# Hybrid block with stick-breaking attention, spatial gating and gated output projection

A Trainium2 kernel in Tile, and a series of changes to it. Each change is traced through the code, then its result is given.

The kernel normalises `x`, projects it through groups of seven Strassen-style products, runs stick-breaking attention and a spatial gating branch, and merges both through gated up-projections and `w_out`. Most operands are split into a high `F32R` part and a low remainder, and the matmuls accumulate in PSUM tiles tagged `X`, `Y`, `Z`, `z` and `o`. Apart from the filling of a few constants, each operation is first recorded as a `Task` by `Plan.add`, which derives `deps` from overlapping boxes of the same buffer. `issue()` then replays all tasks against modelled costs, slot counts and per-tag turns, and emits the instructions in the order in which that replay starts them. Intermediate results such as `kq_hi`, `za`, `gates` and `u` pass through DRAM tiles, and Tile supplies the waits between engines and DMAs.

## The inputs

The reference program's inputs, by name, type and shape:

~~~text
x: float32 [1, 1024, 1024]
norm_g: float32 [1, 1024]
w_in: float32 [1, 1024, 5632]
sgu_ln_g: float32 [1, 8, 64]
sgu_ln_b: float32 [1, 8, 64]
w_spatial: float32 [1, 8, 128, 128]
b_spatial: float32 [1, 8, 128]
w_up_a: float32 [1, 512, 1024]
w_up_b: float32 [1, 512, 1024]
w_out: float32 [1, 1024, 1024]
final_norm_g: float32 [1024]
~~~

## The kernel

This version passes the check below.

~~~python
import heapq
import math
from contextlib import ExitStack
import concourse.bass as bass
import concourse.tile as tile
from concourse import mybir
from concourse.masks import make_identity
from concourse._compat import with_exitstack
F32 = mybir.dt.float32
F32R = mybir.dt.float32r
AF = mybir.ActivationFunctionType
ALU = mybir.AluOpType
AX = mybir.AxisListType
P = 128
S = 1024
D = 1024
KT = 8
EPS = 1e-6
GELU_C = 0.044715
GELU_S = 1.5957691216057308
LAT = 0.7
SCAN = 2.0
class Buf:
    def __init__(self, plan, tag, shape, dt):
        self.plan, self.tag, self.shape, self.dt = plan, tag, tuple(shape), dt
        self.order = None
        self.psum = tag in plan.psum_tags
        self.touched = []
        self.left = 0
        self.held = tag not in plan.slots
        self.tile = None
    def __getitem__(self, idx):
        return View(self, idx if isinstance(idx, tuple) else (idx,))
    @property
    def all(self):
        return View(self, ())
    def ap(self):
        if self.tile is None:
            self.tile = self.plan.make_tile(self)
        return self.tile
class View:
    def __init__(self, buf, idx, post=None):
        self.buf, self.idx, self.post = buf, idx, post
        box = []
        for d, size in enumerate(buf.shape):
            i = idx[d] if d < len(idx) else slice(None)
            if isinstance(i, int):
                box.append((i, i + 1))
            else:
                box.append(i.indices(size)[:2])
        self.box = ((0, 1),) if buf.psum else tuple(box)
        self.n = math.prod(b - a for a, b in box[1:])
    def map(self, fn):
        prev = self.post
        v = View(self.buf, self.idx, (lambda a: fn(prev(a))) if prev else fn)
        return v
    def f32(self):
        return self.map(lambda a: a.bitcast(F32))
    def ap(self):
        a = self.buf.ap()
        if self.idx:
            a = a[self.idx]
        return self.post(a) if self.post else a
def raw_words(v):
    return v.ap().bitcast(F32) if v.buf.dt == F32R else v.ap()
class Task:
    __slots__ = ("eng", "cost", "fn", "bufs", "deps", "users", "idx", "prio", "tail", "waiting", "ready", "end")
class Plan:
    def __init__(self, tc, make_tile, slots, psum_tags):
        self.tc, self.nc, self.make_tile = tc, tc.nc, make_tile
        self.slots, self.psum_tags = dict(slots), psum_tags
        self.tag_count = {}
        self.tasks = []
        self.offset = 0
    def buf(self, tag, shape=(P, 512), dt=F32):
        return Buf(self, tag, shape, dt)
    def add(self, eng, cost, fn, out, ins, tail=0.0):
        t = Task()
        t.eng, t.cost, t.fn, t.tail = eng, cost, fn, tail
        t.idx = len(self.tasks)
        t.prio = t.idx + (self.offset if eng != "PE" else 0)
        t.deps, t.users, t.bufs = set(), [], []
        for v, write in [(v, True) for v in out] + [(v, False) for v in ins]:
            b = v.buf
            for box, w, other in b.touched:
                if (w or write) and other is not t and all(a < d and c < e for (a, e), (c, d) in zip(box, v.box)):
                    t.deps.add(other)
            b.touched.append((v.box, write, t))
            if b.order is None:
                b.order = self.tag_count.get(b.tag, 0)
                self.tag_count[b.tag] = b.order + 1
            if b not in t.bufs:
                t.bufs.append(b)
                b.left += 1
        for o in t.deps:
            o.users.append(t)
        self.tasks.append(t)
    def mm(self, out, lhsT, rhs, start, stop, **kw):
        self.add("PE", max(0.109, rhs.n * 0.000417 + 0.0135),
                 lambda: self.nc.tensor.matmul(out.ap(), lhsT=lhsT.ap(), rhs=rhs.ap(), start=start, stop=stop, **kw),
                 [out], [lhsT, rhs])
    def transpose(self, out, in_, ident):
        self.add("PE", 0.109, lambda: self.nc.tensor.transpose(out=out.ap(), in_=in_.ap(), identity=ident.ap()),
                 [out], [in_, ident])
    def act(self, out, in_, func, scale=1.0, accum=None):
        cost = in_.n * 0.000833 + (0.165 if in_.buf.psum else 0.2) + (0.19 if accum is not None else 0)
        ins, outs = [in_], [out] + ([accum] if accum is not None else [])
        if isinstance(scale, View):
            ins.append(scale)
            cost += 0.093
        def fn():
            kw = {"accum_out": accum.ap()} if accum is not None else {}
            sc = scale.ap() if isinstance(scale, View) else scale
            return self.nc.scalar.activation(out=out.ap(), in_=in_.ap(), func=func, scale=sc, **kw)
        self.add("ACT", cost, fn, outs, ins)
    def act_add(self, out, in_, col, scale=1.0):
        self.add("ACT", in_.n * 0.000833 + 0.25,
                 lambda: self.nc.scalar.activation(out=out.ap(), in_=in_.ap(), func=AF.Identity, bias=col.ap(),
                                                   scale=scale),
                 [out], [in_, col])
    def copy(self, out, in_):
        self.add("ACT", in_.n * 0.000833 + (0.165 if in_.buf.psum else 0.2),
                 lambda: self.nc.scalar.copy(out=out.ap(), in_=in_.ap()), [out], [in_])
    def copy2x(self, out, in_):
        self.add("DVE", in_.n * (0.001042 if in_.buf.psum else 0.00052) + 0.15,
                 lambda: self.nc.vector.tensor_copy(out.ap(), in_.ap()), [out], [in_])
    def tt(self, out, in0, in1, op, eng="DVE"):
        e = self.nc.vector if eng == "DVE" else self.nc.gpsimd
        near = in0.buf.psum or in1.buf.psum
        cost = out.n * (0.001042 if near else 0.00135) + 0.15 if eng == "DVE" else out.n * 0.00252 + 0.24
        self.add(eng, cost, lambda: e.tensor_tensor(out=out.ap(), in0=in0.ap(), in1=in1.ap(), op=op),
                 [out], [in0, in1])
    def stt(self, out, in0, scalar, in1, op0, op1):
        ins = [in0, in1] + ([scalar] if isinstance(scalar, View) else [])
        self.add("DVE", out.n * 0.001042 + 0.2,
                 lambda: self.nc.vector.scalar_tensor_tensor(
                     out=out.ap(), in0=in0.ap(), scalar=scalar.ap() if isinstance(scalar, View) else scalar,
                     in1=in1.ap(), op0=op0, op1=op1), [out], ins)
    def ts(self, out, in0, s1, s2, op0, op1=None, eng="DVE"):
        e = self.nc.vector if eng == "DVE" else self.nc.gpsimd
        cost = out.n * 0.00052 + 0.15 if eng == "DVE" else 0.2
        kw = {"op1": op1} if op1 is not None else {}
        self.add(eng, cost, lambda: e.tensor_scalar(out=out.ap(), in0=in0.ap(), scalar1=s1, scalar2=s2, op0=op0,
                                                    **kw), [out], [in0])
    def reduce(self, out, in_):
        self.add("DVE", in_.n * 0.001042 + 0.15,
                 lambda: self.nc.vector.tensor_reduce(out=out.ap(), in_=in_.ap(), axis=AX.X, op=ALU.add),
                 [out], [in_])
    def scan_mult(self, out, in_, init=None):
        self.add("DVE", in_.n * 0.00255 + 0.14,
                 lambda: self.nc.vector.tensor_tensor_scan(out.ap(), in_.ap(), in_.ap(),
                                                           1.0 if init is None else init.ap(), op0=ALU.mult,
                                                           op1=ALU.bypass),
                 [out], [in_] + ([] if init is None else [init]))
    def scan(self, out, in_, floor, init):
        self.add("DVE", in_.n * 0.00255 + 0.14,
                 lambda: self.nc.vector.tensor_tensor_scan(out.ap(), in_.ap(), floor.ap(), init, op0=ALU.mult,
                                                           op1=ALU.max), [out], [in_, floor])
    def move(self, out, in_):
        self.add("POOL", 0.15, lambda: self.nc.gpsimd.tensor_copy(out.ap(), in_.ap()), [out], [in_])
    def causal(self, v, fill):
        self.add("POOL", 0.6,
                 lambda: self.nc.gpsimd.affine_select(out=v.ap(), in_=v.ap(), pattern=[[-1, P]],
                                                      compare_op=ALU.is_gt, fill=fill, base=0,
                                                      channel_multiplier=1), [v], [v])
    def rsqrt(self, out, in_, nhalf):
        self.tt(out, in_, nhalf, ALU.pow, eng="POOL")
        self.tasks[-1].cost = 0.3 + 0.165 * out.n
    def hi_lo(self, hi, lo, src, eng="DVE"):
        self.copy(hi, src)
        self.tt(lo, src, hi.f32(), ALU.subtract, eng=eng)
    def load(self, out, dram, queue=None):
        q = queue or self.nc.sync
        rows = out.box[0][1] - out.box[0][0]
        view = isinstance(dram, View)
        self.add("DMA", out.n * rows * 4 / 360e3 + 0.02,
                 lambda: q.dma_start(out=raw_words(out), in_=dram.ap() if view else dram), [out], [dram] if view else [],
                 tail=2.0)
    def store(self, dram, in_, queue=None):
        q = queue or self.nc.sync
        view = isinstance(dram, View)
        self.add("DMA", in_.n * P * 4 / 360e3 + 0.02,
                 lambda: q.dma_start(out=dram.ap() if view else dram, in_=raw_words(in_)), [dram] if view else [], [in_],
                 tail=2.0)
    def issue(self):
        now, seq = 0.0, 0
        events = []
        ready = {}
        busy = {}
        turn = {}
        free = dict(self.slots)
        order = []
        for t in self.tasks:
            t.waiting, t.ready = len(t.deps), 0.0
            busy.setdefault(t.eng, 0.0)
            ready.setdefault(t.eng, [])
            if not t.deps:
                heapq.heappush(ready[t.eng], (t.prio, t.idx, t))
        def can_start(t):
            need = {}
            for b in t.bufs:
                if not b.held:
                    need.setdefault(b.tag, []).append(b.order)
            for tag, orders in need.items():
                nxt = turn.get(tag, 0)
                if free[tag] < len(orders) or sorted(orders) != list(range(nxt, nxt + len(orders))):
                    return False
            return True
        done = 0
        while done < len(self.tasks):
            started = False
            for eng, heap in ready.items():
                if busy[eng] > now + 1e-9:
                    continue
                skipped = []
                pick = None
                while heap:
                    item = heapq.heappop(heap)
                    if can_start(item[2]):
                        pick = item[2]
                        break
                    skipped.append(item)
                for item in skipped:
                    heapq.heappush(heap, item)
                if pick is None:
                    continue
                for b in pick.bufs:
                    if not b.held:
                        b.held = True
                        free[b.tag] -= 1
                        turn[b.tag] = turn.get(b.tag, 0) + 1
                order.append(pick)
                pick.end = now + pick.cost
                busy[eng] = pick.end
                seq += 1
                heapq.heappush(events, (pick.end, seq, 0, pick))
                done += 1
                started = True
            if started:
                continue
            if not events:
                stuck = [(t.idx, t.eng, [(b.tag, b.order, b.held, turn.get(b.tag, 0), free[b.tag]) for b in t.bufs])
                         for h in ready.values() for _, _, t in sorted(h)[:4]]
                raise RuntimeError(f"no operation can start: {stuck[:12]}")
            now = events[0][0]
            while events and events[0][0] <= now + 1e-9:
                _, _, kind, t = heapq.heappop(events)
                if kind == 1:
                    heapq.heappush(ready[t.eng], (t.prio, t.idx, t))
                elif kind == 2:
                    free[t] += 1
                elif kind == 0:
                    for u in t.users:
                        lag = t.tail if t.eng == "DMA" else 0.0 if u.eng == t.eng else LAT
                        u.ready = max(u.ready, now + lag)
                        u.waiting -= 1
                        if u.waiting == 0:
                            seq += 1
                            heapq.heappush(events, (max(u.ready, now), seq, 1, u))
                    for b in t.bufs:
                        b.left -= 1
                        if b.left == 0 and b.tag in free:
                            seq += 1
                            heapq.heappush(events, (now + t.tail + LAT, seq, 2, b.tag))
        self.length = max(t.end for t in self.tasks)
        for t in order:
            ins = t.fn()
            if t.eng != "DMA":
                self.tc.keep_in_program_order(ins)
PAIRS = ([(4 + p, p) for p in range(4)] + [(12, 13), (14, 15)] + [(28 + 2 * e, 29 + 2 * e) for e in range(8)]
         + [(16, 17), (24, 25), (18, 19), (26, 27), (20, 21), (22, 23)])
KQ, ZA, GATE, U, ZB, VB = 0, 4, 6, (14, 16), (15, 17), (18, 19)
@with_exitstack
def hybrid_block(
    ctx: ExitStack,
    tc: tile.TileContext,
    x: bass.AP,
    norm_g: bass.AP,
    w_pairs: bass.AP,
    w_v: bass.AP,
    sgu_ln_g: bass.AP,
    sgu_ln_b: bass.AP,
    w_spatial: bass.AP,
    b_spatial: bass.AP,
    w_up: bass.AP,
    w_out: bass.AP,
    final_norm_g: bass.AP,
    out: bass.AP,
):
    nc = tc.nc
    const = ctx.enter_context(tc.tile_pool(name="const", bufs=1))
    sb = ctx.enter_context(tc.tile_pool(name="sb", bufs=1))
    dram = ctx.enter_context(tc.tile_pool(name="dram", bufs=1, space=bass.MemoryType.DRAM))
    ps = ctx.enter_context(tc.tile_pool(name="ps", bufs=1, space=bass.MemoryType.PSUM))
    slots = {"T": 14, "k": 6, "r": 5, "ak": 4, "e": 4, "f1": 4, "f2": 6, "a": 7, "b": 8, "os": 2, "s": 16,
             "X": 1, "Y": 1, "Z": 1, "z": 2, "tr": 2, "o": 1}
    psum_tags = {"X", "Y", "Z", "z", "tr", "o"}
    uid = [0]
    def make_tile(b):
        uid[0] += 1
        name = f"{b.tag}{uid[0]}"
        if b.tag == "d":
            return dram.tile(list(b.shape), b.dt, name=name)
        if b.tag == "c":
            return const.tile(list(b.shape), b.dt, name=name)
        pool = ps if b.psum else sb
        return pool.tile(list(b.shape), b.dt, tag=b.tag, name=name, bufs=slots[b.tag])
    pl = Plan(tc, make_tile, slots, psum_tags)
    buf = pl.buf
    def cbuf(shape):
        return buf("c", shape)
    ident = cbuf((P, P))
    make_identity(nc, ident.ap())
    ident = ident.all
    nhalf = cbuf((P, 16))
    nc.vector.memset(nhalf.ap(), -0.5)
    one = cbuf((P, 16))
    nc.vector.memset(one.ap(), 1.0)
    sums = cbuf((P, 16))
    gcol = cbuf((P, 16))
    shift = cbuf((P, 4, P))
    carry = cbuf((P, 64))
    def small(c=1):
        return buf("s", (P, 16))[:, 0:c]
    def blocks(v, k):
        return v.map(lambda a: a.rearrange("p (k c) -> p k c", k=k))
    def half_of(half):
        return slice(half * 512, half * 512 + 512)
    def rms_scale(ss_in, cols):
        ms = small(cols)
        pl.ts(ms, ss_in, EPS, None, ALU.add, eng="POOL")
        r = small(cols)
        pl.rsqrt(r, ms, nhalf[:, 0:cols])
        return r
    QUAD = (P, 4, 512)
    xb = [buf("k", (P, D)) for _ in range(8)]
    gb = buf("T", (P, D))
    wv_raw = [None] * 8
    for i in range(8):
        if i < 6:
            pl.load(xb[i].all, x[i * P:(i + 1) * P, :])
        if i == 0:
            pl.load(gb.all, norm_g.broadcast_to([P, D]))
        if i < 4:
            for kt in (2 * i, 2 * i + 1):
                if kt < 7:
                    wv_raw[kt] = buf("a")
                    pl.load(wv_raw[kt].all, w_v[kt])
    def pair_of(tag="T"):
        return [buf(tag, QUAD, F32R), buf(tag, QUAD, F32R)]
    b11_raw, b21_raw = buf("T", QUAD), buf("T", QUAD)
    hq = {(0, 0): pair_of(), (1, 0): pair_of()}
    wv_hi = [buf("T", QUAD, F32R) for _ in range(2)]
    wv_lo = [buf("f1", dt=F32R) for _ in range(3)] + [buf("f2", dt=F32R) for _ in range(5)]
    b12_raw, t1_raw, t2_raw = buf("T", QUAD), buf("T", QUAD), buf("T", QUAD)
    hq[1, 1] = pair_of()
    b12 = [[buf("r", dt=F32R) for _ in range(4)], [buf("e", dt=F32R) for _ in range(4)]]
    def make_h(i):
        half, cs = i // 4, slice((i % 4) * P, (i % 4) * P + P)
        xt = xb[i]
        if i >= 6:
            pl.load(xt.all, x[i * P:(i + 1) * P, :])
        junk = buf("ak", (P, D), mybir.dt.bfloat16)
        ss = small()
        pl.act(junk.all, xt.all, AF.Square, scale=1.0 / 32, accum=ss)
        r = rms_scale(ss, 1)
        for kq in range(2):
            fs = slice(kq * 512, kq * 512 + 512)
            pl.stt(xt[:, fs], xt[:, fs], r, gb[:, fs], ALU.mult, ALU.mult)
            tr = buf("tr")
            for k in range(4):
                kt = kq * 4 + k
                pl.transpose(tr[:, k * P:(k + 1) * P], xt[:, kt * P:(kt + 1) * P], ident)
            src = blocks(tr.all, 4)
            if half == 0:
                pl.hi_lo(hq[kq, 0][0][:, :, cs], hq[kq, 0][1][:, :, cs], src)
                pl.copy((b11_raw, b21_raw)[kq][:, :, cs], src)
            elif kq == 0:
                pl.copy(b12_raw[:, :, cs], src)
                for k in range(4):
                    ks = slice(k * P, (k + 1) * P)
                    pl.copy(b12[0][k][:, cs], tr[:, ks])
                    pl.tt(b12[1][k][:, cs], tr[:, ks], b12[0][k][:, cs].f32(), ALU.subtract)
                pl.tt(t1_raw[:, :, cs], src, b11_raw[:, :, cs], ALU.subtract)
            else:
                pl.hi_lo(hq[1, 1][0][:, :, cs], hq[1, 1][1][:, :, cs], src)
                pl.tt(t2_raw[:, :, cs], src, t1_raw[:, :, cs], ALU.subtract)
                pl.tt(b12_raw[:, :, cs], src, b12_raw[:, :, cs], ALU.subtract)
    def h_block(i, kt):
        half, cs, kq = i // 4, slice((i % 4) * P, (i % 4) * P + P), kt // 4
        if (kq, half) == (0, 1):
            return b12[0][kt % 4][:, cs], b12[1][kt % 4][:, cs]
        q = hq[kq, half]
        return q[0][:, kt % 4, cs], q[1][:, kt % 4, cs]
    v_all = buf("d", (8, P, 8, P))
    vacc = [0]
    def v_unit(i):
        acc = buf(("X", "Y", "Z", "o")[i % 4])
        n = 0
        for kt in range(KT):
            hh, hl = h_block(i, kt)
            whi, wlo = wv_hi[kt // 4][:, kt % 4, :], wv_lo[kt].all
            for a, b in ((hh, whi), (hl, whi), (hh, wlo)):
                pl.mm(acc.all, a, b, n == 0, n == 23)
                n += 1
        for a in range(2):
            st = buf("b", (P, 4, P), F32R)
            src = blocks(acc[:, a * 256:a * 256 + 256], 4)
            pl.hi_lo(st[:, :, 0:64], st[:, :, 64:128], src)
            pl.store(v_all[i, :, 4 * a:4 * a + 4, :], st.all)
    for i in range(4):
        make_h(i)
        for kt in (2 * i, 2 * i + 1):
            if kt == 7:
                wv_raw[kt] = buf("a")
                pl.load(wv_raw[kt].all, w_v[kt])
            pl.hi_lo(wv_hi[kt // 4][:, kt % 4, :], wv_lo[kt].all, wv_raw[kt].all)
    for i in range(4):
        v_unit(i)
    for i in range(4, 8):
        make_h(i)
    for i in range(4, 8):
        v_unit(i)
    def split_quad(raws):
        hi, lo = pair_of()
        for c in range(2):
            if len(raws) == 1:
                cs = slice(2 * c, 2 * c + 2)
                pl.hi_lo(hi[:, cs, :], lo[:, cs, :], raws[0][:, cs, :])
            else:
                cs = slice(2 * c, 2 * c + 2)
                pl.hi_lo(hi[:, cs, :], lo[:, cs, :], raws[c].all)
        return hi, lo
    t4_raw = [buf("k", (P, 2, 512)) for _ in range(2)]
    for c in range(2):
        cs = slice(2 * c, 2 * c + 2)
        pl.tt(t4_raw[c].all, b21_raw[:, cs, :], t2_raw[:, cs, :], ALU.subtract)
    T = {1: hq[0, 0], 2: hq[1, 0], 3: hq[1, 1]}
    T[5] = split_quad([t1_raw])
    T[6] = split_quad([t2_raw])
    T[7] = split_quad([b12_raw])
    T[4] = split_quad(t4_raw)
    groups = [0]
    def project(g, use, keep=True):
        use_at, pl.offset = pl.offset, -9000
        def after(j, half, v, in_psum):
            pl.offset = use_at
            use(j, half, v, in_psum)
            pl.offset = -9000
        raw = {}
        for q in ((0, 0), (1, 0), (1, 1), (0, 1)):
            raw[q] = buf("a", (P, 4, P))
            pl.load(raw[q].all, w_pairs[g, 2 * q[0] + q[1]].rearrange("p (k e) -> p k e", e=P))
        def parts(v, eng="DVE"):
            hi, lo = buf("b", (P, 4, P), F32R), buf("b", (P, 4, P), F32R)
            pl.hi_lo(hi.all, lo.all, v.all, eng)
            return hi, lo
        def product(i, w, acc, start, stop=True):
            n = 0
            for kt in range(4):
                for a, b in ((w[0], T[i][0]), (w[0], T[i][1]), (w[1], T[i][0])):
                    pl.mm(acc.all, a[:, kt, :], b[:, kt, :], start and n == 0, stop and n == 11,
                          skip_group_check=True)
                    n += 1
        groups[0] += 1
        y, z, xx = buf("XY"[groups[0] % 2]), buf("Z"), buf("YX"[groups[0] % 2])
        s1 = s2 = s4 = buf("a", (P, 4, P))
        w1 = parts(raw[0, 0])
        pl.tt(s1.all, raw[1, 0].all, raw[1, 1].all, ALU.add, eng="POOL")
        w5 = parts(s1)
        product(1, w1, y, True)
        pl.copy(xx.all, y.all)
        pl.tt(s2.all, s1.all, raw[0, 0].all, ALU.subtract)
        product(5, w5, z, True)
        p5 = buf("f2")
        pl.copy(p5.all, z.all)
        w6 = parts(s2)
        product(6, w6, y, False)
        u2 = buf("f2")
        pl.copy(u2.all, y.all)
        w2 = parts(raw[0, 1], "POOL")
        s3 = raw[1, 0]
        pl.tt(s3.all, raw[0, 0].all, raw[1, 0].all, ALU.subtract, eng="POOL")
        product(2, w2, xx, False)
        after(0, 0, xx.all, True)
        w7 = parts(s3)
        product(7, w7, y, False)
        pl.tt(p5.all, y.all, p5.all, ALU.add)
        after(1, 1, p5.all, False)
        pl.tt(s4.all, raw[0, 1].all, s2.all, ALU.subtract)
        w3 = parts(s4)
        product(3, w3, z, False)
        pl.tt(u2.all, z.all, u2.all, ALU.add)
        after(0, 1, u2.all, False)
        w4 = parts(raw[1, 1], "POOL")
        product(4, w4, y, False)
        if keep:
            c21 = buf("f2")
            pl.copy(c21.all, y.all)
            after(1, 0, c21.all, False)
        else:
            after(1, 0, y.all, True)
        pl.offset = use_at
    kq_hi = [buf("d", (2, P, S)) for _ in range(4)]
    kq_lo = [buf("d", (2, P, S)) for _ in range(4)]
    def near(in_psum):
        return "DVE" if in_psum else "POOL"
    def make_kq(p):
        def use(j, half, v, in_psum):
            hi, lo = buf("f2", dt=F32R), buf("f2", dt=F32R)
            pl.hi_lo(hi.all, lo.all, v, near(in_psum))
            pl.store(kq_hi[p][j, :, half_of(half)], hi.all)
            pl.store(kq_lo[p][j, :, half_of(half)], lo.all)
        project(KQ + p, use)
    za = [buf("d", (P, S)) for _ in range(4)]
    def make_za(a):
        def use(j, half, v, in_psum):
            t = buf("f2")
            pl.act(t.all, v, AF.Sigmoid)
            pl.tt(t.all, v, t.all, ALU.mult, eng=near(in_psum))
            pl.store(za[2 * a + j][:, half_of(half)], t.all)
        project(ZA + a, use)
    gates = [buf("d", (P, S)) for _ in range(16)]
    def make_gates(a):
        def use(j, half, v, in_psum):
            t = buf("f2").all if in_psum else v
            pl.act(t, v, AF.Sigmoid)
            pl.store(gates[2 * a + j][:, half_of(half)], t)
        project(GATE + a, use, False)
    y_a = [buf("d", (P, S)) for _ in range(4)]
    def load_head(p, h):
        hs = slice(64 * h, 64 * h + 64)
        kh, kl, q, v = (buf("k", (P, S), F32R), buf("k", (P, S), F32R), buf("k", (P, S), F32R),
                        buf("k", (P, 8, P), F32R))
        for side in range(2):
            pl.load(kh[64 * side:64 * side + 64, :], kq_hi[p][0, hs, :])
        pl.load(q[0:64, :], kq_hi[p][1, hs, :])
        pl.load(q[64:128, :], kq_lo[p][1, hs, :])
        for side in range(2):
            pl.load(kl[64 * side:64 * side + 64, :], kq_lo[p][0, hs, :])
        pl.load(v.all, v_all[:, :, 2 * p + h, :].map(lambda a: a.rearrange("b p c -> p b c")))
        return kh, kl, q, v
    first_one = cbuf((P, 512))
    nc.vector.memset(first_one.ap(), 0.0)
    nc.vector.tensor_copy(first_one.ap()[:, 384:512], ident.ap())
    def attn_row(kh, kl, q, i, c, cr):
        diag = i // 4 == c
        w = (i % 4 + 1) * P if diag else 512
        z = buf("z")[:, 0:w]
        qs, ks = q[:, i * P:(i + 1) * P], slice(512 * c, 512 * c + w)
        pl.mm(z, qs, kh[:, ks], True, False)
        pl.mm(z, qs, kl[:, ks], False, True)
        keep, beta = buf("ak", (P, 544)), buf("r")
        pl.act(keep[:, 0:w], z, AF.Sigmoid, scale=-0.125)
        pl.act(beta[:, 0:w], z, AF.Sigmoid, scale=0.125)
        edge = keep[:, w:w + 1]
        kr = keep[:, 0:w].map(lambda a: a[:, ::-1])
        if diag:
            pl.add("POOL", 0.15, lambda: nc.gpsimd.memset(edge.ap(), 0.0), [edge], [])
            pl.scan(kr, kr, first_one[:, 512 - w:512].map(lambda a: a[:, ::-1]), 0.0)
            if c == 1:
                pl.copy(cr, keep[:, 0:1])
        else:
            pl.copy(edge, cr)
            pl.scan_mult(kr, kr, cr)
        pl.tt(beta[:, 0:w], beta[:, 0:w], keep[:, 1:w + 1], ALU.mult, eng="DVE" if diag else "POOL")
        return beta
    def attn_step(kh, kl, q, v, p, h, ch, os_):
        o = buf("o")
        first = True
        for c in range(ch, -1, -1):
            crs = [carry[:, 8 * (2 * p + h) + ii:8 * (2 * p + h) + ii + 1] for ii in range(4)]
            w = [attn_row(kh, kl, q, 4 * ch + ii, c, crs[ii]) for ii in range(4)]
            for j in range(4):
                i0 = j if c == ch else 0
                off = i0 * P
                tr = buf("tr")
                for ii in range(i0, 4):
                    pl.transpose(tr[:, ii * P:(ii + 1) * P], w[ii][:, j * P:(j + 1) * P], ident)
                wh, wl = buf("e", dt=F32R), buf("e", dt=F32R)
                pl.hi_lo(wh[:, off:512], wl[:, off:512], tr[:, off:512])
                va = v[:, 4 * c + j, :]
                pl.mm(o[:, off:512], va, wh[:, off:512], first, False)
                pl.mm(o[:, off:512], va, wl[:, off:512], False, c == 0 and j == 3)
                first = False
        mine, other = slice(64 * h, 64 * h + 64), slice(64 - 64 * h, 128 - 64 * h)
        pl.copy(os_[mine, :], o[other, :])
        pl.tt(os_[mine, :], o[mine, :], os_[mine, :], ALU.add)
        if h == 1:
            g = buf("f1")
            pl.load(g.all, za[p][:, half_of(ch)])
            pl.tt(os_.all, os_.all, g.all, ALU.mult, eng="POOL")
            if p < 3:
                pl.store(y_a[p][:, half_of(ch)], os_.all)
    pl.load(gcol[:, 0:4], sgu_ln_g)
    def mix_weights(e):
        raw = buf("a", (P, 2, P))
        pl.load(raw.all, w_spatial[:, 2 * e:2 * e + 2, :])
        cut = raw[64:128, :, 0:64]
        pl.add("DVE", 0.25, lambda: nc.vector.memset(cut.ap(), 0.0), [cut], [])
        w = buf("b", (P, 4, P), F32R)
        pl.hi_lo(w[:, 0:2, :], w[:, 2:4, :], raw.all)
        return w
    def gelu_gate(v, tag="f1"):
        t = buf(tag)
        pl.act(t.all, v, AF.Square)
        pl.act_add(t.all, t.all, one[:, 0:1], GELU_C)
        pl.tt(t.all, t.all, v, ALU.mult)
        pl.act(t.all, t.all, AF.Sigmoid, scale=GELU_S)
        return t
    uz = [buf("d", (P, S)) for _ in range(4)]
    u = [buf("d", (P, S)) for _ in range(4)]
    y_b = [buf("d", (P, S)) for _ in range(4)]
    def make_u(a):
        def use(j, half, v, in_psum):
            t = gelu_gate(v)
            pl.tt(t.all, t.all, v, ALU.mult, eng=near(in_psum))
            pl.store(u[2 * a + j][:, half_of(half)], t.all)
        project(U[a], use)
    def make_zb(a):
        def use(j, half, v, in_psum):
            t = buf("f1")
            pl.act(t.all, v, AF.Sigmoid)
            pl.tt(t.all, t.all, v, ALU.mult, eng=near(in_psum))
            us = buf("f1")
            pl.load(us.all, u[2 * a + j][:, half_of(half)])
            pl.tt(us.all, us.all, t.all, ALU.mult, eng="POOL")
            pl.store(uz[2 * a + j][:, half_of(half)], us.all)
        project(ZB[a], use)
    def wide(v):
        return v.map(lambda a: a.unsqueeze(2).broadcast_to([P, 8, 64]))
    def make_shift(e, ws):
        lnb = buf("f1", (P, 4, P))
        pl.load(lnb[:, 0, :], sgu_ln_b.rearrange("o g c -> o (g c)")[:, e * P:(e + 1) * P].broadcast_to([P, P]))
        for gl in range(2):
            pl.load(lnb[64 * gl:64 * gl + 64, 1, :], b_spatial[2 * e + gl].unsqueeze(0).broadcast_to([64, P]))
        hl = buf("e", (P, 4, P), F32R)
        hi, lo = hl[:, 0, :], hl[:, 1, :]
        pl.hi_lo(hi, lo, lnb[:, 0, :])
        acc = buf("o")
        for n, (w, b) in enumerate(((0, hi), (0, lo), (1, hi))):
            pl.mm(acc[:, 0:256], b, ws[:, 2 * w:2 * w + 2, :], n == 0, n == 2)
        for gl in range(2):
            rows = slice(64 * gl, 64 * gl + 64)
            pl.tt(shift[rows, e, :], acc[rows, gl * P:gl * P + P], lnb[rows, 1, :], ALU.add)
    def make_vb(a):
        ws = {}
        def use(j, half, v, in_psum):
            e = 2 * a + j
            if j not in ws:
                ws[j] = mix_weights(e)
                make_shift(e, ws[j])
            t = gelu_gate(v, "r")
            pl.tt(t.all, t.all, v, ALU.mult, eng=near(in_psum))
            tr = buf("tr")
            for n in range(4):
                pl.transpose(tr[:, n * P:(n + 1) * P], t[:, n * P:(n + 1) * P], ident)
            t3 = blocks(t.all, 8)
            mu = small(8)
            pl.reduce(mu, blocks(tr.all, 8))
            pl.stt(t3, wide(mu), -1.0 / 64, blocks(tr.all, 8), ALU.mult, ALU.add)
            sq = buf("f1")
            pl.act(sq.all, t.all, AF.Square, scale=0.125)
            vs = small(8)
            pl.reduce(vs, blocks(sq.all, 8))
            r = rms_scale(vs, 8)
            pl.tt(t3, t3, wide(r), ALU.mult)
            hi, lo = buf("e", (P, 4, P), F32R), buf("e", (P, 4, P), F32R)
            pl.hi_lo(hi.all, lo.all, blocks(t.all, 4))
            mx = buf("ak", (P, 4, P))
            acc = buf("o")
            for gl in range(2):
                g = 2 * e + gl
                cs = slice(gl * 64, gl * 64 + 64)
                av = acc[:, gl * 256:gl * 256 + 256].map(lambda a: a.rearrange("p (n c) -> p n c", c=64))
                for n, (w, b) in enumerate(((0, hi), (0, lo), (1, hi))):
                    pl.mm(av, ws[j][:, 2 * w + gl, :], b[:, :, cs], gl == 0 and n == 0, gl == 1 and n == 2, skip_group_check=True)
            pl.copy(mx.all.map(lambda a: a.rearrange("p n (g c) -> p g n c", c=64)),
                    acc.all.map(lambda a: a.rearrange("p (g n c) -> p g n c", g=2, c=64)))
            tm = buf("z")
            for n in range(4):
                pl.transpose(tm[:, n * P:(n + 1) * P], mx[:, n, :], ident)
            m4 = mx.all
            pl.stt(m4, blocks(tm.all, 4), gcol[:, e:e + 1],
                   shift[:, e, :].map(lambda a: a.unsqueeze(1).broadcast_to([P, 4, P])), ALU.mult, ALU.add)
            us = buf("f1")
            pl.load(us.all, uz[e][:, half_of(half)])
            pl.tt(us.all, us.all, mx.all.map(lambda a: a.rearrange("p n c -> p (n c)")), ALU.mult, eng="POOL")
            pl.store(y_b[e][:, half_of(half)], us.all)
        project(VB[a], use)
    def ahead(fn, *args):
        pl.offset = -6000
        fn(*args)
        pl.offset = 0
    sums_of = {}
    def head(p, h):
        parts = load_head(p, h)
        for ch in range(2):
            if h == 0:
                sums_of[p, ch] = buf("os")
            attn_step(*parts, p, h, ch, sums_of[p, ch])
    make_kq(0)
    make_u(0)
    make_zb(0)
    make_vb(0)
    make_za(0)
    head(0, 0)
    ahead(make_u, 1)
    ahead(make_zb, 1)
    ahead(make_vb, 1)
    head(0, 1)
    ahead(make_kq, 1)
    ahead(make_gates, 0)
    ahead(make_gates, 1)
    head(1, 0)
    ahead(make_kq, 2)
    ahead(make_gates, 2)
    head(1, 1)
    ahead(make_za, 1)
    ahead(make_gates, 3)
    head(2, 0)
    ahead(make_kq, 3)
    ahead(make_gates, 4)
    head(2, 1)
    ahead(make_gates, 5)
    head(3, 0)
    ahead(make_gates, 6)
    head(3, 1)
    ahead(make_gates, 7)
    ys = {}
    def load_y(br, half):
        yh, yl = pair_of()
        for p in range(4):
            if br == 0 and p == 3:
                raw = sums_of[p, half]
            else:
                raw = buf("a")
                pl.load(raw.all, (y_a, y_b)[br][p][:, half_of(half)])
            pl.hi_lo(yh[:, p, :], yl[:, p, :], raw.all)
        ys[br, half] = (yh, yl)
    accs = [0]
    def acc_buf(tags):
        accs[0] += 1
        return buf(tags[accs[0] % len(tags)])
    def up_weights(br, e, hi, lo):
        raw = buf("a", (P, 4, P))
        pl.load(raw.all, w_up[e, br].rearrange("p (k e) -> p k e", e=P))
        pl.hi_lo(hi, lo, raw.all)
        return hi, lo
    def up(br, e, half, w, tags, use):
        t = buf("f2")
        pl.load(t.all, gates[8 * br + e][:, half_of(half)])
        acc = acc_buf(tags)
        n = 0
        for kt in range(4):
            for a, b in ((0, 0), (0, 1), (1, 0)):
                pl.mm(acc.all, sub(w[a], slice(kt * P, (kt + 1) * P)), ys[br, half][b][:, kt, :], n == 0, n == 11)
                n += 1
        pl.tt(t.all, acc.all, t.all, ALU.mult)
        use(e, half, t)
    def sub(v, fs):
        return View(v.buf, v.idx[:-1] + (fs,)) if len(v.idx) > 1 else v.buf[:, fs]
    merged_b = [buf("d", (P, S)) for _ in range(8)]
    def up_b():
        for half in range(2):
            load_y(1, half)
        for e in range(8):
            w = up_weights(1, e, buf("b", (P, 512), F32R).all, buf("b", (P, 512), F32R).all)
            for half in range(2):
                up(1, e, half, w, "XYZ", lambda e, half, t: pl.store(merged_b[e][:, half_of(half)], t.all))
    ahead(up_b)
    m_hi, m_lo = [], []
    for e in range(8):
        if e < 6:
            mt = buf("T", (P, 2, S), F32R)
            m_hi.append(mt[:, 0, :])
            m_lo.append(mt[:, 1, :])
        else:
            m_hi.append(buf("k", (P, S), F32R).all)
            m_lo.append(buf("k", (P, S), F32R).all)
    wo = [[], []]
    wo_tags = ["r"] * 4 + ["e"] * 4 + ["ak"] * 2 + ["f1"] * 2
    def wo_parts(kt, c):
        raw = buf("a")
        pl.load(raw.all, w_out[kt, :, c * 512:c * 512 + 512])
        if c == 0:
            if kt < 6:
                hi, lo = [buf(tag, dt=F32R).all for tag in wo_tags[2 * kt:2 * kt + 2]]
            else:
                t = buf("k", (P, 2, 512), F32R)
                hi, lo = t[:, 0, :], t[:, 1, :]
        else:
            hi, lo = wo1[kt // 4][0][:, kt % 4, :], wo1[kt // 4][1][:, kt % 4, :]
        pl.hi_lo(hi, lo, raw.all)
        wo[c].append((hi, lo))
    wa = [buf("T", QUAD, F32R) for _ in range(4)]
    wa = [up_weights(0, e, wa[e // 2][:, 2 * (e % 2), :], wa[e // 2][:, 2 * (e % 2) + 1, :]) for e in range(8)]
    def merge(e, half, t):
        fs = half_of(half)
        t1 = buf("f2")
        pl.load(t1.all, merged_b[e][:, fs])
        pl.tt(t.all, t.all, t1.all, ALU.add)
        pl.hi_lo(sub(m_hi[e], fs), sub(m_lo[e], fs), t.all)
    def up_a(half, tags):
        load_y(0, half)
        for e in range(8):
            up(0, e, half, wa[e], tags, merge)
    TAGS = ("X", "Y", "Z", "z", "z", "o")
    ahead(up_a, 0, "XYZ")
    up_a(1, TAGS)
    for e in range(8):
        wo_parts(e, 0)
    wo1 = [pair_of(), pair_of()]
    for kt in range(KT):
        wo_parts(kt, 1)
    fg = [buf("b"), buf("b")]
    for c in range(2):
        pl.load(fg[c].all, final_norm_g[c * 512:c * 512 + 512].unsqueeze(0).broadcast_to([P, 512]))
    res = {}
    for c in range(2):
        for a in range(2):
            t = buf("T", (P, 4, 512))
            for i in range(4):
                res[c, 4 * a + i] = t[:, i, :]
            for n in range(2):
                r0 = (4 * a + 2 * n) * P
                pl.load(t[:, 2 * n:2 * n + 2, :],
                        x[r0:r0 + 256, c * 512:c * 512 + 512].rearrange("(b p) d -> p b d", p=P))
    def out_unit(i, c, n0, n1, ss):
        acc = acc_buf(TAGS)[:, 0:n1 - n0]
        n = 0
        for kt in range(KT):
            whi, wlo = wo[c][kt]
            for a, b in ((m_hi, whi), (m_hi, wlo), (m_lo, whi)):
                pl.mm(acc, sub(a[kt], slice(i * P, (i + 1) * P)), sub(b, slice(n0, n1)) if len(b.idx) else
                      b.buf[:, n0:n1], n == 0, n == 23)
                n += 1
        rs = sub(res[c, i], slice(n0, n1))
        pl.tt(rs, acc, rs, ALU.add)
        junk = buf("f2")
        pl.act(junk[:, 0:n1 - n0], rs, AF.Square, scale=1.0 / 32, accum=ss)
    for i in range(8):
        si = sums[:, i:i + 1]
        out_unit(i, 0, 0, 512, si)
        pl.ts(si, si, EPS, None, ALU.add, eng="POOL")
        rs = res[0, i]
        pl.tt(rs, rs, fg[0].all, ALU.mult, eng="POOL")
    for i in range(8):
        si = sums[:, i:i + 1]
        orow = out[i * P:(i + 1) * P, :]
        cuts = (0, 512) if i < 7 else (0, 256, 512)
        for n0, n1 in zip(cuts, cuts[1:]):
            ss = small()
            out_unit(i, 1, n0, n1, ss)
            pl.tt(si, si, ss, ALU.add)
        r = small()
        pl.rsqrt(r, si, nhalf[:, 0:1])
        r0, r1 = res[0, i], res[1, i]
        pl.act(r0, r0, AF.Copy, scale=r)
        pl.store(orow[:, 0:512], r0, nc.scalar)
        pl.stt(r1, r1, r, fg[1].all, ALU.mult, ALU.mult)
        pl.store(orow[:, 512:1024], r1)
    pl.issue()
def kernel(**inputs):
    import numpy as _np
    import concourse.bacc as _bacc
    from concourse.bass_utils import run_bass_kernel_spmd as _run
    nc = _bacc.Bacc("TRN2", target_bir_lowering=False, num_devices=1, dynamic_dma_scratch_size=1024)
    given = {n: _np.asarray(a) for n, a in inputs.items()}
    w_in = given["w_in"].reshape(8, P, 44, P)
    pairs = _np.stack([_np.stack([w_in[4 * kh:4 * kh + 4, :, t].transpose(1, 0, 2).reshape(P, 512)
                                  for t in ts for kh in range(2)]) for ts in PAIRS])
    laid = {
        "x": given["x"].reshape(1024, 1024),
        "norm_g": given["norm_g"],
        "w_pairs": pairs,
        "w_v": given["w_in"].reshape(8, P, 5632)[:, :, 1024:1536],
        "sgu_ln_g": given["sgu_ln_g"][0].reshape(4, P).T,
        "sgu_ln_b": given["sgu_ln_b"],
        "w_spatial": given["w_spatial"][0].transpose(2, 0, 1),
        "b_spatial": given["b_spatial"][0],
        "w_up": _np.stack([given[n][0].reshape(4, P, 8, P).transpose(2, 1, 0, 3).reshape(8, P, 512)
                           for n in ("w_up_a", "w_up_b")], axis=1),
        "w_out": given["w_out"].reshape(8, P, 1024),
        "final_norm_g": given["final_norm_g"],
    }
    arrays, args = {}, {}
    for name, a in laid.items():
        a = _np.ascontiguousarray(a)
        arrays[f"in_{name}_dram"] = a
        args[name] = nc.dram_tensor(f"in_{name}_dram", a.shape, mybir.dt.from_np(a.dtype),
                                    kind="ExternalInput").ap()
    o = nc.dram_tensor("out_0_dram", (1024, 1024), F32, kind="ExternalOutput").ap()
    with tile.TileContext(nc) as tc:
        hybrid_block(tc, out=o, **args)
    r = _run(nc, [arrays], core_ids=[0])
    return r.results[0]["out_0_dram"].reshape(1, 1024, 1024)
~~~

## The check

Each version is built for the chip and then run in the instruction-level simulator with its race detector on. The run must end, and the outputs must be finite and agree with the reference within bounds. A version can fail by a data race (a PSUM bank conflict among them), a semaphore race, a deadlock, NaN or inf, wrong values, a read of memory that it has not written, or a refusal by the build. The simulator fills memory that was never written with NaN and refuses most reads of bytes that still belong to an earlier tile. Tile gives a tile its slot at its first write; tiles of one tag take their slots in the order in which the code first writes them, while other ready work may be reordered; a deadlock over slots is found when the kernel is built.

## Change 1, to the kernel above

~~~diff
--- before.py
+++ after.py
@@ -126,8 +126,7 @@
                  lambda: self.nc.vector.tensor_copy(out.ap(), in_.ap()), [out], [in_])
     def tt(self, out, in0, in1, op, eng="DVE"):
         e = self.nc.vector if eng == "DVE" else self.nc.gpsimd
-        near = in0.buf.psum or in1.buf.psum
-        cost = out.n * (0.001042 if near else 0.00135) + 0.15 if eng == "DVE" else out.n * 0.00252 + 0.24
+        cost = out.n * 0.001042 + 0.14 if eng == "DVE" else out.n * 0.0024 + 0.06
         self.add(eng, cost, lambda: e.tensor_tensor(out=out.ap(), in0=in0.ap(), in1=in1.ap(), op=op),
                  [out], [in0, in1])
     def stt(self, out, in0, scalar, in1, op0, op1):
@@ -147,7 +146,7 @@
                  lambda: self.nc.vector.tensor_reduce(out=out.ap(), in_=in_.ap(), axis=AX.X, op=ALU.add),
                  [out], [in_])
     def scan_mult(self, out, in_, init=None):
-        self.add("DVE", in_.n * 0.00255 + 0.14,
+        self.add("DVE", in_.n * 0.0021 + 0.15,
                  lambda: self.nc.vector.tensor_tensor_scan(out.ap(), in_.ap(), in_.ap(),
                                                            1.0 if init is None else init.ap(), op0=ALU.mult,
                                                            op1=ALU.bypass),
~~~

The change gives `tt` and the multiplying scan in `scan_mult` new cost estimates and drops the `near` test from `tt`, which alters the times by which `issue()` orders the tasks. Two things are to be checked: whether `issue()` emits every task after all tasks in its `deps`, and whether the emitted order lets each tag in `slots` hand out its slots without a cycle of waits.

A task enters `ready` either with empty `deps` or when kind 0 events have brought its `waiting` from `len(t.deps)` to 0. Such an event is pushed only after `order.append(pick)` for the task it belongs to. Cost enters through `pick.end = now + pick.cost`, so the new numbers move the time at which a task becomes ready and never put it before a dependency. `near` was a local of `tt` read by `cost` alone; `near(in_psum)` in the block is a separate function.

`can_start` demands a free slot and the tag's next `order`, and a slot returns only when `b.left == 0`, so every user of that tile already stands in `order`. The replay cannot stall at any costs: taken in the order of `add`, `T` peaks at 14 of 14, `k` at 6 of 6, `a` at 7 of 7 and `os` at 2 of 2, and no other tag exceeds its count, so the lowest task not yet started can always get its slots. Under Tile the earliest instruction left finds its slot already released by earlier ones. No cycle closes.

Verdict: it passes the check.

Result: the version passed the check.

## Change 2, to the kernel above

This one passes the check and is taken as given; some later changes start from it.

~~~diff
--- before.py
+++ after.py
@@ -18,7 +18,7 @@
 EPS = 1e-6
 GELU_C = 0.044715
 GELU_S = 1.5957691216057308
-LAT = 0.7
+LAT = 0.5
 SCAN = 2.0
 class Buf:
     def __init__(self, plan, tag, shape, dt):
@@ -64,7 +64,8 @@
 def raw_words(v):
     return v.ap().bitcast(F32) if v.buf.dt == F32R else v.ap()
 class Task:
-    __slots__ = ("eng", "cost", "fn", "bufs", "deps", "users", "idx", "prio", "tail", "waiting", "ready", "end")
+    __slots__ = ("eng", "cost", "fn", "bufs", "deps", "users", "idx", "prio", "tail", "waiting", "ready", "end",
+                 "shared")
 class Plan:
     def __init__(self, tc, make_tile, slots, psum_tags):
         self.tc, self.nc, self.make_tile = tc, tc.nc, make_tile
~~~

## Change 3, on top of change 2

~~~diff
--- before.py
+++ after.py
@@ -18,7 +18,7 @@
 EPS = 1e-6
 GELU_C = 0.044715
 GELU_S = 1.5957691216057308
-LAT = 0.5
+LAT = 0.25
 SCAN = 2.0
 class Buf:
     def __init__(self, plan, tag, shape, dt):
@@ -97,7 +97,7 @@
             o.users.append(t)
         self.tasks.append(t)
     def mm(self, out, lhsT, rhs, start, stop, **kw):
-        self.add("PE", max(0.109, rhs.n * 0.000417 + 0.0135),
+        self.add("PE", max(0.109, rhs.n * 0.000417 + 0.0135) * (2 if rhs.buf.dt == F32 else 1),
                  lambda: self.nc.tensor.matmul(out.ap(), lhsT=lhsT.ap(), rhs=rhs.ap(), start=start, stop=stop, **kw),
                  [out], [lhsT, rhs])
     def transpose(self, out, in_, ident):
~~~

The change halves `LAT` to 0.25 and doubles the modelled cost of a matmul in `mm` whose `rhs` buffer is `F32`. Two things are to be checked: whether the order `issue()` now emits leaves every tile's slot released by work that does not wait on that tile, and whether every `rhs` passed to `mm` is a `View` whose `buf.dt` can be compared with `F32`.

A slot goes back through the kind 2 event, pushed when `b.left` reaches 0, and `b.left` counts every task that touches the tile. All of those tasks are in `order` before the next tile of that tag takes the slot. `LAT` at 0.25 moves the event earlier but still after the last user's end.

So in the emitted list the users that release a slot precede the first write that takes it, and none of them can wait on that later tile. `turn` serves each tag in the order of `add`, where the needs fit: `T` 14 of 14, `k` 6 of 6, `e` 4 of 4, `os` 2 of 2. The lowest task not yet started can therefore always start once the tasks before it have ended.

Every `rhs` is a `View`, being a slice of a `Buf`, its `.all` or a result of `sub`; `wv_lo[kt].all`, `b[:, kt, :]`, `b[:, :, cs]`, `kh[:, ks]`, `wh[:, off:512]` and `ws[:, 2 * w:2 * w + 2, :]` are examples. Each has `buf`, and `Buf.__init__` sets `dt`. All the `rhs` buffers are `F32R`, so the factor is 1 throughout, and the cost never reaches the instruction.

Verdict: it passes the check.

Result: the version passed the check.

## Change 4, on top of change 2

~~~diff
--- before.py
+++ after.py
@@ -80,6 +80,7 @@
         t.eng, t.cost, t.fn, t.tail = eng, cost, fn, tail
         t.idx = len(self.tasks)
         t.prio = t.idx + (self.offset if eng != "PE" else 0)
+        t.shared = eng in ("DVE", "POOL") and len([v for v in ins if v.n > 64 and not v.buf.psum]) > 1
         t.deps, t.users, t.bufs = set(), [], []
         for v, write in [(v, True) for v in out] + [(v, False) for v in ins]:
             b = v.buf
@@ -97,7 +98,7 @@
             o.users.append(t)
         self.tasks.append(t)
     def mm(self, out, lhsT, rhs, start, stop, **kw):
-        self.add("PE", max(0.109, rhs.n * 0.000417 + 0.0135),
+        self.add("PE", max(0.109, rhs.n * 0.000417 + 0.0135) * (2 if rhs.buf.dt == F32 else 1),
                  lambda: self.nc.tensor.matmul(out.ap(), lhsT=lhsT.ap(), rhs=rhs.ap(), start=start, stop=stop, **kw),
                  [out], [lhsT, rhs])
     def transpose(self, out, in_, ident):
@@ -127,8 +128,7 @@
                  lambda: self.nc.vector.tensor_copy(out.ap(), in_.ap()), [out], [in_])
     def tt(self, out, in0, in1, op, eng="DVE"):
         e = self.nc.vector if eng == "DVE" else self.nc.gpsimd
-        near = in0.buf.psum or in1.buf.psum
-        cost = out.n * (0.001042 if near else 0.00135) + 0.15 if eng == "DVE" else out.n * 0.00252 + 0.24
+        cost = out.n * 0.001042 + 0.14 if eng == "DVE" else out.n * 0.0024 + 0.06
         self.add(eng, cost, lambda: e.tensor_tensor(out=out.ap(), in0=in0.ap(), in1=in1.ap(), op=op),
                  [out], [in0, in1])
     def stt(self, out, in0, scalar, in1, op0, op1):
@@ -148,13 +148,13 @@
                  lambda: self.nc.vector.tensor_reduce(out=out.ap(), in_=in_.ap(), axis=AX.X, op=ALU.add),
                  [out], [in_])
     def scan_mult(self, out, in_, init=None):
-        self.add("DVE", in_.n * 0.00255 + 0.14,
+        self.add("DVE", in_.n * 0.0021 + 0.15,
                  lambda: self.nc.vector.tensor_tensor_scan(out.ap(), in_.ap(), in_.ap(),
                                                            1.0 if init is None else init.ap(), op0=ALU.mult,
                                                            op1=ALU.bypass),
                  [out], [in_] + ([] if init is None else [init]))
     def scan(self, out, in_, floor, init):
-        self.add("DVE", in_.n * 0.00255 + 0.14,
+        self.add("DVE", in_.n * 0.0021 + 0.15,
                  lambda: self.nc.vector.tensor_tensor_scan(out.ap(), in_.ap(), floor.ap(), init, op0=ALU.mult,
                                                            op1=ALU.max), [out], [in_, floor])
     def move(self, out, in_):
@@ -176,15 +176,15 @@
         view = isinstance(dram, View)
         self.add("DMA", out.n * rows * 4 / 360e3 + 0.02,
                  lambda: q.dma_start(out=raw_words(out), in_=dram.ap() if view else dram), [out], [dram] if view else [],
-                 tail=2.0)
+                 tail=5.0)
     def store(self, dram, in_, queue=None):
         q = queue or self.nc.sync
         view = isinstance(dram, View)
         self.add("DMA", in_.n * P * 4 / 360e3 + 0.02,
                  lambda: q.dma_start(out=dram.ap() if view else dram, in_=raw_words(in_)), [dram] if view else [], [in_],
-                 tail=2.0)
+                 tail=5.0)
     def issue(self):
-        now, seq = 0.0, 0
+        now, seq, port = 0.0, 0, 0.0
         events = []
         ready = {}
         busy = {}
@@ -232,6 +232,8 @@
                         turn[b.tag] = turn.get(b.tag, 0) + 1
                 order.append(pick)
                 pick.end = now + pick.cost
+                if pick.shared:
+                    pick.end = port = max(now, port) + pick.cost
                 busy[eng] = pick.end
                 seq += 1
                 heapq.heappush(events, (pick.end, seq, 0, pick))
@@ -700,34 +702,16 @@
             if h == 0:
                 sums_of[p, ch] = buf("os")
             attn_step(*parts, p, h, ch, sums_of[p, ch])
-    make_kq(0)
-    make_u(0)
-    make_zb(0)
-    make_vb(0)
-    make_za(0)
-    head(0, 0)
-    ahead(make_u, 1)
-    ahead(make_zb, 1)
-    ahead(make_vb, 1)
-    head(0, 1)
-    ahead(make_kq, 1)
-    ahead(make_gates, 0)
-    ahead(make_gates, 1)
-    head(1, 0)
-    ahead(make_kq, 2)
-    ahead(make_gates, 2)
-    head(1, 1)
-    ahead(make_za, 1)
-    ahead(make_gates, 3)
-    head(2, 0)
-    ahead(make_kq, 3)
-    ahead(make_gates, 4)
-    head(2, 1)
-    ahead(make_gates, 5)
-    head(3, 0)
-    ahead(make_gates, 6)
-    head(3, 1)
-    ahead(make_gates, 7)
+    ORDER = ("u0 kq0 zb0 vb0 +za0 +u1 zb1 vb1 h0 +g2 kq1 h1 h2 g4 h3 +kq3 "
+             "+g0 +kq2 h4 +za1 g5 g6 g3 h5 h6 h7 g1 +g7")
+    groups_of = {"kq": make_kq, "u": make_u, "zb": make_zb, "vb": make_vb, "za": make_za, "g": make_gates}
+    for word in ORDER.split():
+        name = word.strip("+0123456789")
+        n = int(word[-1])
+        if name == "h":
+            head(n // 2, n % 2)
+        else:
+            (ahead if word[0] == "+" else lambda fn, k: fn(k))(groups_of[name], n)
     ys = {}
     def load_y(br, half):
         yh, yl = pair_of()
~~~

The change retunes costs and DMA tails, models a port shared by `DVE` and `POOL` tasks in `issue()`, and takes the sequence of groups and heads from `ORDER`. Two things are to be checked: whether `ORDER` places each writer of `kq_hi`, `za`, `u`, `uz` and `gates` before its loads, and whether the order emitted under `port` lets every tag's slots be reused without deadlock.

`Plan.add` finds dependencies only on tasks already added, so each DRAM writer must come first. `u0` precedes `zb0`, which loads `u`, and `zb0` precedes `vb0`, which loads `uz`; `+u1 zb1 vb1` repeats this. `head(n // 2, n % 2)` needs `kq0` before `h0`, `kq1` before `h2`, `kq2` before `h4` and `kq3` before `h6`, and all hold. `za` is loaded only for `h == 1`: `+za0` stands before `h1`, and `+za1`, which writes `za[2]` and `za[3]`, before `h5`. The gates 0 to 7 appear once each, all before `up_b`.

`add` sets `shared` on every task, and `port` can only make `pick.end` later, so dependencies keep their order. A slot still passes on only after `b.left == 0`. In the new order of `add`, `T[1]` to `T[7]` hold 14 of 14 `T`, a head 4 of 6 `k`, a group 5 of 7 `a`, the ascending heads 2 of 2 `os`, and no tag anywhere exceeds its count. The lowest unstarted task can always get its slots, and the emitted list inherits that property.

Verdict: it passes the check.

Result: the version passed the check.

## Change 5, on top of change 4

~~~diff
--- before.py
+++ after.py
@@ -170,13 +170,13 @@
     def hi_lo(self, hi, lo, src, eng="DVE"):
         self.copy(hi, src)
         self.tt(lo, src, hi.f32(), ALU.subtract, eng=eng)
-    def load(self, out, dram, queue=None):
+    def load(self, out, dram, queue=None, tail=5.0):
         q = queue or self.nc.sync
         rows = out.box[0][1] - out.box[0][0]
         view = isinstance(dram, View)
         self.add("DMA", out.n * rows * 4 / 360e3 + 0.02,
                  lambda: q.dma_start(out=raw_words(out), in_=dram.ap() if view else dram), [out], [dram] if view else [],
-                 tail=5.0)
+                 tail=tail)
     def store(self, dram, in_, queue=None):
         q = queue or self.nc.sync
         view = isinstance(dram, View)
@@ -339,16 +339,21 @@
     xb = [buf("k", (P, D)) for _ in range(8)]
     gb = buf("T", (P, D))
     wv_raw = [None] * 8
-    for i in range(8):
-        if i < 6:
-            pl.load(xb[i].all, x[i * P:(i + 1) * P, :])
+    idle = buf("o")
+    for n in range(7):
+        pl.mm(idle[:, 0:P], shift[:, 0, :], shift[:, 0, :], True, True)
+    START = 2.2
+    g_rows = [buf("z") for _ in range(2)]
+    for i in range(6):
+        pl.load(xb[i].all, x[i * P:(i + 1) * P, :], tail=START)
         if i == 0:
-            pl.load(gb.all, norm_g.broadcast_to([P, D]))
-        if i < 4:
-            for kt in (2 * i, 2 * i + 1):
-                if kt < 7:
-                    wv_raw[kt] = buf("a")
-                    pl.load(wv_raw[kt].all, w_v[kt])
+            pl.load(gb[0:1, :], norm_g, tail=START)
+            for c in range(2):
+                pl.mm(g_rows[c].all, shift[0:1, 0, :], gb[0:1, half_of(c)], True, True)
+        for kt in ((0, 1), (2, 3, 4, 5), (6, 7), ())[i] if i < 4 else ():
+            if kt < 7:
+                wv_raw[kt] = buf("a")
+                pl.load(wv_raw[kt].all, w_v[kt], tail=START)
     def pair_of(tag="T"):
         return [buf(tag, QUAD, F32R), buf(tag, QUAD, F32R)]
     b11_raw, b21_raw = buf("T", QUAD), buf("T", QUAD)
@@ -362,18 +367,21 @@
         half, cs = i // 4, slice((i % 4) * P, (i % 4) * P + P)
         xt = xb[i]
         if i >= 6:
-            pl.load(xt.all, x[i * P:(i + 1) * P, :])
+            pl.load(xt.all, x[i * P:(i + 1) * P, :], tail=START)
         junk = buf("ak", (P, D), mybir.dt.bfloat16)
         ss = small()
         pl.act(junk.all, xt.all, AF.Square, scale=1.0 / 32, accum=ss)
         r = rms_scale(ss, 1)
         for kq in range(2):
             fs = slice(kq * 512, kq * 512 + 512)
-            pl.stt(xt[:, fs], xt[:, fs], r, gb[:, fs], ALU.mult, ALU.mult)
+            pl.stt(xt[:, fs], xt[:, fs], r, g_rows[kq].all, ALU.mult, ALU.mult)
             tr = buf("tr")
             for k in range(4):
                 kt = kq * 4 + k
                 pl.transpose(tr[:, k * P:(k + 1) * P], xt[:, kt * P:(kt + 1) * P], ident)
+            if i == 0 and kq == 1:
+                for k in range(8):
+                    pl.transpose(idle[:, 0:P], xt[:, 512:512 + P], ident)
             src = blocks(tr.all, 4)
             if half == 0:
                 pl.hi_lo(hq[kq, 0][0][:, :, cs], hq[kq, 0][1][:, :, cs], src)
@@ -407,20 +415,24 @@
                 pl.mm(acc.all, a, b, n == 0, n == 23)
                 n += 1
         for a in range(2):
-            st = buf("b", (P, 4, P), F32R)
+            st = buf("b" if i < 6 else "ak", (P, 4, P), F32R)
             src = blocks(acc[:, a * 256:a * 256 + 256], 4)
             pl.hi_lo(st[:, :, 0:64], st[:, :, 64:128], src)
             pl.store(v_all[i, :, 4 * a:4 * a + 4, :], st.all)
     for i in range(4):
         make_h(i)
-        for kt in (2 * i, 2 * i + 1):
+        for kt in ((0, 1), (2, 3, 4, 5), (6, 7), ())[i]:
             if kt == 7:
                 wv_raw[kt] = buf("a")
-                pl.load(wv_raw[kt].all, w_v[kt])
-            pl.hi_lo(wv_hi[kt // 4][:, kt % 4, :], wv_lo[kt].all, wv_raw[kt].all)
+                pl.load(wv_raw[kt].all, w_v[kt], tail=START)
+            hi = wv_hi[kt // 4][:, kt % 4, :]
+            pl.copy2x(hi, wv_raw[kt].all)
+            pl.tt(wv_lo[kt].all, wv_raw[kt].all, hi.f32(), ALU.subtract, eng="POOL")
     for i in range(4):
+        if i == 3:
+            make_h(4)
         v_unit(i)
-    for i in range(4, 8):
+    for i in range(5, 8):
         make_h(i)
     for i in range(4, 8):
         v_unit(i)
@@ -434,15 +446,17 @@
                 cs = slice(2 * c, 2 * c + 2)
                 pl.hi_lo(hi[:, cs, :], lo[:, cs, :], raws[c].all)
         return hi, lo
+    T = {1: hq[0, 0], 2: hq[1, 0], 3: hq[1, 1]}
+    T[5] = split_quad([t1_raw])
+    T[6] = split_quad([t2_raw])
+    T[7] = split_quad([b12_raw])
+    pl.offset = -12000
     t4_raw = [buf("k", (P, 2, 512)) for _ in range(2)]
     for c in range(2):
         cs = slice(2 * c, 2 * c + 2)
         pl.tt(t4_raw[c].all, b21_raw[:, cs, :], t2_raw[:, cs, :], ALU.subtract)
-    T = {1: hq[0, 0], 2: hq[1, 0], 3: hq[1, 1]}
-    T[5] = split_quad([t1_raw])
-    T[6] = split_quad([t2_raw])
-    T[7] = split_quad([b12_raw])
     T[4] = split_quad(t4_raw)
+    pl.offset = 0
     groups = [0]
     def project(g, use, keep=True):
         use_at, pl.offset = pl.offset, -9000
~~~

The change adds warm-up PE work, builds the `norm_g` rows in PSUM as `g_rows` by matmul with `shift`, and reorders the start and the making of `T[4]`. Two things are to be checked: whether `shift[:, 0, :]` is written, with ones in row 0, before these matmuls read it, and whether the `T` slots suffice while `b21_raw` and `t2_raw` wait for the `t4_raw` subtractions.

`shift` is a `cbuf`. Its only writer is `pl.tt(shift[rows, e, :], ...)` in `make_shift`, reached from `make_vb`; no `memset` fills it, unlike `nhalf`, `one` and `first_one`. When the seven `pl.mm(idle[:, 0:P], shift[:, 0, :], shift[:, 0, :], True, True)` are added, its `touched` list holds no write, so they gain no dependency on a writer, and `make_shift` later waits for them. The `o` slot is free, so they are the first PE tasks and read bytes never written.

The `g_rows` matmuls repeat the fault but come later, after the load of `gb`. On a chip the idle products harm nothing, since nobody reads them; `g_rows`, however, would scale `norm_g` by leftover bytes instead of ones.

The `T` slots are sufficient. Six `hq` tiles, `t2_raw`, `b12_raw`, `b21_raw`, `T[5]` and `T[6]` make 13, so the second tile of `T[7]` must wait. The `t4_raw` subtractions need only `k` slots and then free `b21_raw` and `t2_raw`. The version fails on `shift`.

Verdict: it reads memory that it has not written, or goes out of bounds.

Result: the version read memory that it had not written, or went out of bounds.

~~~text
RuntimeError: Attempt to read data for sbuf tensor c6_79 (id: 10) accessed memory that's uninitialized
~~~
